# A change to a kernel

A Trainium2 kernel in raw Bass for eight cores. Each change is traced through the code before it is run; then its result is given, and at the end why.

## The inputs

From the reference program:

~~~python
D_MODEL = 1024
BATCH = 1
SEQ = 1024
DEPTH = 1
CHUNK = 64
N_MIXERS = 2
N_FOX = (DEPTH + N_MIXERS - 1) // N_MIXERS
N_S5 = DEPTH // N_MIXERS
FOX_HEADS = 16
FOX_HEAD_DIM = 64
FOX_WIDTH = FOX_HEADS * FOX_HEAD_DIM
Q_BLOCK = 128
FORGET_BIAS_INIT = 2.0
S5_WIDTH = D_MODEL
S5_GROUP = 16
S5_GROUPS = S5_WIDTH // S5_GROUP
S5_STATE = 64
DT_MIN = 1e-3
DT_MAX = 1e-1
PLE_DIM = 256
RMS_EPS = 1e-6
NEG_INF = -1e30
kernel_name = "fox_s5_interleaved_sandwich_ple"
~~~

The reference program's inputs, by name, type and shape, before any split over the cores:

~~~text
x: float32 [1, 1024, 1024]
p: float32 [1, 1, 1024, 256]
ln_pre: float32 [1, 1024]
ln_post: float32 [1, 1024]
fox_w_in: float32 [1, 1024, 4112]
fox_b_f: float32 [1, 16]
fox_w_out: float32 [1, 1024, 1024]
s5_w_in: float32 [0, 1024, 2048]
s5_lambda_re: float32 [0, 64, 64]
s5_lambda_im: float32 [0, 64, 64]
s5_log_dt: float32 [0, 64]
s5_b_re: float32 [0, 64, 64, 16]
s5_b_im: float32 [0, 64, 64, 16]
s5_c_re: float32 [0, 64, 16, 64]
s5_c_im: float32 [0, 64, 16, 64]
s5_d: float32 [0, 1024]
s5_w_glu: float32 [0, 1024, 1024]
s5_b_glu: float32 [0, 1024]
s5_w_out: float32 [0, 1024, 1024]
ple_w_proj: float32 [1, 256, 1024]
ple_w_gate: float32 [1, 1024, 1024]
ple_b_gate: float32 [1, 1024]
~~~

## The kernel

This version passes the check below. Parts that the changes do not touch are left out, as marked.

~~~python
from contextlib import ExitStack
import numpy as np
import concourse.bass as bass
from concourse import mybir
from concourse.alu_op_type import AluOpType as ALU
F32 = mybir.dt.float32
F32R = mybir.dt.float32r
ACT = mybir.ActivationFunctionType
CORES = 8
P = 128
D = 1024
T = 1024
KT = D // P
TT = T // P
HEADS = 16
HD = 64
PAIRS = HEADS // 2
OWN = P // CORES
PLE = 256
PK = PLE // P
EPS = 1e-6
NEG = -1e30
BIG = 3e38
HALF = 512
SCALE = HD ** -0.5
MMS = 3
S_HALF = (0, 0, 1)
M_HALF = (0, 1, 0)
CHUNK_HEADS = (5, 5, 6)
HEAD_AT = (0, 5, 10)
CHUNKS = len(CHUNK_HEADS)
CHUNK_W = [n * HD + (HEADS if c == 0 else 0) for c, n in enumerate(CHUNK_HEADS)]
FIRST_COLS, LATER_COLS = slice(0, CHUNK_W[0]), slice(CHUNK_W[0], 2 * CHUNK_W[0])
FIRST_PARTS = (slice(0, 2 * P), slice(2 * P, 4 * P), slice(4 * P, T))
WARM_UP = (8, 4)
FIRST_AT = tuple(part.start // P for part in FIRST_PARTS)
HEAD_X = KT + FIRST_PARTS[0].stop
HEAD_W = HEAD_X + CHUNK_W[0]
X_PARTS = [FIRST_PARTS] + [(slice(0, HALF), slice(HALF, T))] * 3 + [(slice(0, T),)] * (KT - 4)
STAGES = 4
BLOCK = 32
ROW_AT = 2 * (TT + 1)
KK = KT // 2
EARLY_END = KK + 1
UNITS = ([("V", c, i) for c in range(CHUNKS) for i in range(KK)]
# ... lines 46 to 50 left out
UNIT = {u: n for n, u in enumerate(UNITS)}
FIRST_K = UNIT["K", 1, 0]
def unit_width(u):
    kind, c, _ = UNITS[u]
    return 2 * CHUNK_W[c] if kind == "V" else D
FIRST_Q = UNIT["Q", 0, 0]
SPLIT_AT = (["A", "B", "kt1", "pt", "vs"] * len(UNITS))[:FIRST_K]
SPLIT_AT += ["A", "B", "xqt", "A", "w01", "B", "vc0", "A", "B", "vc1", "A", "vc2", "B", "kt0", "x0", "x1", "x3", "er"]
SPLIT_AT += [f"x{n}" for n in range(4, KT)] + ["A", "kt1", "w01"]
RAW_AT = [u % 3 if u < FIRST_Q else (0, 1, 2, "lp", "cb")[(u - FIRST_Q) % 5] if u < FIRST_K else 2 if u == FIRST_K
          else "in " + SPLIT_AT[u] for u in range(len(UNITS))]
def prior(places, u):
    before = [w for w in range(u) if places[w] == places[u]]
    return before[-1] if before else None
LO_DVE = [(kind == "V" and n < 2) or (u < FIRST_K and kind in "QZK" and u % 3 != 0)
          or (kind, n, i) in (("G", 0, 3), *(("G", 1, k) for k in range(KK))) for u, (kind, n, i) in enumerate(UNITS)]
def valid(kt):
    return P - OWN * kt
EARLY_KEYS = HALF // P
EARLY_AT = [sum(valid(j) for j in range(k)) for k in range(EARLY_KEYS + 1)]
EARLY_W = EARLY_AT[-1]
LATE_Q = valid(EARLY_KEYS)
STEPS = 3
LATE = 2
TURN_SEQ = (0, LATE, 1)
SB, A_BANK, B_BANK = 0, 7, 3
TB = [4] * (HEADS - 1) + [2]
LATE_TB = 5
OB = [6] * (HEADS - 1) + [0]
OT = 6
Q_BANK, Z_BANK = (2, 4), (5, 6)
Y_BANK, E_BANK, G_BANK, X1_BANK = (7, 1), (2, 3), (0, 4, 7), (5, 6, 1, 4)
P_TILE = 2
FINISH = (slice(0, HALF), slice(HALF, HALF + HALF // 2), slice(HALF + HALF // 2, D))
FILL = ([("K", p, h, k) for p in range(PAIRS) for h in range(2) for k in range(KT)]
        + [("Y", 0, h, k) for h in range(2) for k in range(KT - 2)])
LEAD = 4
def order():
    out, at = [], 0
    def fill(n):
        nonlocal at
        for f in FILL[at:at + n]:
            out.append(("fill", *f))
            if f[0] == "K" and f[3] == KT - 1:
                out.append(("k_drain", f[1], f[2]))
        at += n
    def split(*units):
        out.extend(("split", UNIT[u]) for u in units)
    def load(*units):
        out.extend(("load", UNIT[u]) for u in units)
    split(*(("Q", 1, i) for i in range(KK)))
    out += [("group", "Q", 0, k) for k in range(KT)] + [("q_drain", 0)]
    split(*(("Z", 0, i) for i in range(KK)))
    out += [("group", "Q", 1, k) for k in range(KT)] + [("q_drain", 1)]
    split(("K", 0, 0), *(("Z", 1, i) for i in range(KK)))
# ... lines 106 to 155 left out
    split(("Y", 0, 3))
    out += [("logits", pr), ("v_split", h1)]
    split(("Y", 1, 3))
    out += [("p_hi",), ("p_lo",)]
    split(("G", 0, 0))
    out += [("reduce", pr, j) for j in range(STEPS)] + [("top", pr)] + [("exp", pr, j) for j in TURN_SEQ]
    out += [("o_sum", h0 - 1), ("gate", h0 - 1)]
    fill(4)
    out += [("gate_turn", pr - 1), ("gate_split", pr - 1)]
    for j in TURN_SEQ:
        out += [("turn", pr, j), ("turn_split", pr, j)]
    fill(2)
    out += [("weigh", h0), ("fold", h0), ("sums", pr), ("weigh", h1), ("fold", h1)]
    split(("E", 0, 0), ("G", 0, 1))
    fill(1)
    out += [("o_sum", h0), ("gate", h0), ("o_sum", h1), ("gate", h1), ("bias_split",)]
    out += [("root_table",)]
    fill(1)
    out += [("fill", "Y", 0, 0, KT - 2), ("gate_turn", pr), ("gate_split", pr)]
    split(("G", 0, 2))
    out += [("fill", "Y", 0, 1, KT - 2)] + [("fill", "Y", 0, n, KT - 1) for n in range(2)]
    out += [("post_norm",), ("hi", UNIT["G", 0, 3])] + [("fill", "E", 0, n, k) for k in range(PK) for n in range(2)]
    out += [("x1_sum", 0), ("x1_turn", 0), ("x1_sum", 1), ("x1_turn", 1), ("y_late",), ("gate_bias",)]
    out += [("x1_split", 0), ("x1_sum", 2), ("x1_split", 1), ("x1_sum", 3), ("hi", UNIT["G", 1, 0]), ("lo", UNIT["G", 0, 3])]
    out += [("group", "G", 0, k) for k in range(2)] + [("x1_turn", 2), ("x1_turn", 3), ("x1_split", 2), ("x1_split", 3)]
    out += [("lo", UNIT["G", 1, 0])] + [("group", "G", 0, k) for k in range(2, KT)]
    split(*(("G", 1, i) for i in range(1, KK)))
    out += [("g_bias",)]
    out += [("sigmoid_table",), ("finish", 0)]
    for part in (1, 2):
        out += [("group", "G", part, k) for k in range(KT)] + [("finish", part)]
    return out
ORDER = order()
def build(nc, first, x_t, x_n, xq, xq_t, p_t, mask, w_units, f_bias, g_post, b_gate, scratch, rstd_row, out):
    with ExitStack() as ctx:
        def sb(name, shape, dt):
            return ctx.enter_context(nc.sbuf_tensor(name, shape, dt))
        def sem(name):
            return ctx.enter_context(nc.semaphore(name))
        vs = sb("vs", [P, 2, TT, 2, HD], F32R)
        qt = sb("qt", [P, 2, PAIRS, P], F32R)
        mask_sb = sb("mask_sb", [P, T], F32)
        pt = sb("pt", [P, 2 * D + 2 * P], F32R)
        sz = sb("sz", [P, D], F32)
        kw = sb("kw", [P, HALF], F32)
        ident = sb("ident", [P, P], F32)
        fold_ident = sb("fold_ident", [P, HD], F32)
        ones = sb("ones", [P, P], F32)
# ... lines 204 to 209 left out
        ycol = sb("ycol", [P, 7], F32)
# ... lines 211 to 216 left out
        def shared(name, shape):
            with nc.sbuf_tensor(name, shape, F32) as first:
                pass
            return first, sb(name + "_split", shape, F32R)
# ... lines 221 to 223 left out
        xqt_raw, xqt = shared("xqt", [P, 2, KT, P])
# ... lines 225 to 229 left out
        ps = ctx.enter_context(nc.psum_tensor("ps", [P, 8, HALF], F32))
        def f32(ap):
            return ap.bitcast(F32)
        def half(n):
            return slice(n * HALF, (n + 1) * HALF)
        def halves(ap):
            return ap[:, 0], ap[:, 1]
        def v_cols(pr):
            return v_w[:, :, pr * P:(pr + 1) * P]
# ... lines 239 to 250 left out
        def w_split(u, h):
            ap = split_place[SPLIT_AT[u]][h]
            return ap if len(ap.shape) == 3 else ap[:, 0:unit_width(u)]
        def w_cols(u, h, at, n):
            ap = split_place[SPLIT_AT[u]][h]
            return ap[:, at // P:(at + n) // P] if len(ap.shape) == 3 else ap[:, at:at + n]
        def w_raw(u):
            return raw_place[RAW_AT[u]][:, 0:unit_width(u)] if RAW_AT[u] in raw_place else place_raw[SPLIT_AT[u]]
# ... lines 259 to 269 left out
        x1, yg, work = v[:, 2], v[:, 3], v[:, 4]
# ... lines 271 to 292 left out
        (k_ready, x_free, k_whole, k_hi, k_lo, cb_masked, logits_ready, logits_set, probs_set, turned, pt_hi, pt_lo) = map(sem, (
            "k_ready", "x_free", "k_whole", "k_hi", "k_lo", "cb_masked", "logits_ready", "logits_set", "probs_set", "turned",
            "pt_hi", "pt_lo"))
        (q_blocked, top_set, sum_set) = map(sem, ("q_blocked", "top_set", "sum_set"))
        (vs_hi, vs_lo, pv_done, folded, rinv_set, o_summed, oz_set, oz_turned, oz_hi, oz_lo) = map(sem, (
            "vs_hi", "vs_lo", "pv_done", "folded", "rinv_set", "o_summed", "oz_set", "oz_turned", "oz_hi", "oz_lo"))
# ... lines 299 to 303 left out
        def lo_done(u):
            return (w_lo_dve if LO_DVE[u] else w_lo_pool), sum(LO_DVE[w] == LO_DVE[u] for w in range(u + 1))
        def loaded(u):
            return w_in[RAW_AT[u]], 16 * sum(RAW_AT[w] == RAW_AT[u] for w in range(u + 1))
        def turn_count(pr, j):
            return STEPS * pr + TURN_SEQ.index(j) + 1
        def x_pieces(k, i):
            return sum(len(parts) for parts in X_PARTS[1:k]) + i + 1
        def used(u):
            kind, n, i = UNITS[u]
            if kind == "K":
                return k_ready, 2 * n + 2
            if kind == "E" and n == PK - 1:
                return ple_ready, 2
            if kind != "E" and i == KK - 1:
                return (v_ready, (n + 1) * TT) if kind == "V" else ({"Q": q_ready, "Z": z_ready, "Y": y_ready, "G": g_ready}[kind], n + 1)
            inner = [w for w in range(u + 1) if UNITS[w][0] == "E" and UNITS[w][1] < PK - 1
                     or UNITS[w][0] not in "KE" and UNITS[w][2] < KK - 1]
            return w_used, len(inner)
        @block.sync
        def _(sp):
# ... lines 325 to 350 left out
            def x_tile_free(k):
                sp.wait_ge(*((x_free, k + 1) if k < KT - 1 else (k_ready, 2 * PAIRS)))
            def load_unit(u):
                before = prior(RAW_AT, u)
                if RAW_AT[u] not in raw_place:
                    place_free(u)
                elif before is not None:
                    sp.wait_ge(*lo_done(before))
                elif RAW_AT[u] in ("lp", "cb"):
                    sp.wait_ge(gate_dve, 6)
                raw, unit = w_raw(u), w_units[u, 0:P * unit_width(u)].rearrange("(p n) -> p n", p=P)
                if len(raw.shape) == 3:
                    unit = unit.rearrange("p (t n) -> p t n", t=TT)
                sp.dma_start(raw, unit).then_inc(w_in[RAW_AT[u]], 16)
            def load_bias(pr):
                for r in range(2):
                    if pr:
                        sp.wait_ge(logits_set, STEPS * (pr - 1) + r + 1)
                    sp.dma_start(cb_part[r], scratch[2 * pr + r:2 * pr + r + 1, half(0)].to_broadcast([P, HALF])).then_inc(cb_in[r], 16)
                if pr:
                    sp.wait_ge(logits_set, STEPS * pr)
                else:
                    sp.wait_ge(*lo_done(max(u for u in range(FIRST_K) if RAW_AT[u] == "cb")))
                for r in range(2):
                    sp.dma_start(cb_part[LATE][side[r]], scratch[2 * pr + r:2 * pr + r + 1, half(1)].to_broadcast([LATE_Q, HALF])
                                 ).then_inc(cb_in[LATE], 16)
            def load_rows(t):
                if t >= STAGES:
                    sp.wait_ge(squares, t - STAGES + 1)
                sp.dma_start(x_rows[t % STAGES], x_n[t]).then_inc(row_in[t % STAGES], 16)
            def load_piece(k, part, landed):
                sp.dma_start(v[:, k, part], x_t[k, P * part.start:P * part.stop].rearrange("(p n) -> p n", p=P)).then_inc(landed, 16)
# ... lines 383 to 422 left out
            for what, *a in ORDER:
# ... lines 424 to 435 left out
                if what == "late_load" and a[0] == "norm":
                    sp.wait_ge(logits_set, STEPS * PAIRS - 1)
                    sp.dma_start(g_post_b, g_post.to_broadcast([P, D])).then_inc(g_post_in, 16)
                    sp.wait_ge(logits_set, STEPS * PAIRS)
                    sp.dma_start(b_first, b_gate[:, half(0)].to_broadcast([P, HALF])).then_inc(b_in, 16)
            for n, part in enumerate(FINISH):
# ... lines 442 to 445 left out
        def _(pool):
            tt = nc.gpsimd.tensor_tensor
            def split_lo(u):
                if not LO_DVE[u]:
                    pool.wait_ge(w_hi, u + 1)
                    tt(w_split(u, 1), w_raw(u), f32(w_split(u, 0)), ALU.subtract).then_inc(w_lo_pool, 1)
            nc.gpsimd.memset(ident[:], 0.0).then_inc(zeros_set, 1)
            nc.gpsimd.memset(fold_ident[:], 0.0).then_inc(zeros_set, 1)
            nc.gpsimd.memset(f32(pt[:, 2 * D:]), 0.0).then_inc(zeros_set, 1)
            nc.gpsimd.memset(ones[:], 1.0).then_inc(const_set, 1)
            pool.wait_ge(zeros_set, 2)
            nc.gpsimd.affine_select(out=ident[:], in_=ident[:], compare_op=ALU.not_equal, fill=1.0, base=0,
                                    pattern=[[-1, P]], channel_multiplier=1).then_inc(const_set, 1)
            for r in range(2):
                pool.wait_ge(const_set, r + 2)
                nc.gpsimd.affine_select(out=fold_ident[:], in_=fold_ident[:], compare_op=ALU.not_equal, fill=1.0,
                                        base=-HD * r, pattern=[[-1, HD]], channel_multiplier=1).then_inc(const_set, 1)
            for u in range(FIRST_Q + KK):
                split_lo(u)
            for what, *a in ORDER:
                if what in ("split", "lo"):
                    split_lo(a[0])
                elif what == "mask":
                    pr, j = a
                    if pr == 0 and j == 0:
                        pool.wait_ge(mask_in, 16)
                    pool.wait_ge(cb_in[j], (32 if j == LATE else 16) * (pr + 1))
                    tt(cb_part[j], cb_part[j], mask_sb[:, half(j // LATE)], ALU.add).then_inc(cb_masked, 1)
                elif what == "p_lo":
                    pool.wait_ge(p_hi, 1)
                    tt(p_sp[1], p_raw, f32(p_sp[0]), ALU.subtract).then_inc(p_lo, 1)
                elif what == "v_split":
                    h = a[0]
                    pool.wait_ge(vs_hi, h + 1)
                    tt(vs[:, h % 2, :, 1, :], v[:, :, h * HD:(h + 1) * HD], f32(vs[:, h % 2, :, 0, :]),
                       ALU.subtract).then_inc(vs_lo, 1)
        @block.tensor
        def _(pe):
# ... lines 484 to 536 left out
            def group(kind, n, h, k):
# ... lines 538 to 542 left out
                pe.wait_ge(*lo_done(u))
                if kind == "Q" and first:
                    if h == 0:
                        pe.wait_ge(xqt_lo, 1)
                        pe.wait_ge(v_used_act, (CHUNKS - 1) * TT // 2 + Q_BANK[0] // 2 + 1)
                    else:
                        pe.wait_ge(v_used_dve, CHUNKS * TT // 2)
                        pe.wait_ge(v_used_act, CHUNKS * TT // 2)
                if kind == "K" and first and n:
                    pe.wait_ge(k_lo, 2 * n - 1 + h)
                if kind == "Y" and first:
                    if h == 0:
                        pe.wait_ge(k_lo, 2 * PAIRS - 1)
                    else:
                        pe.wait_ge(logits_set, STEPS * PAIRS - 1)
                if kind == "Y":
                    pe.wait_ge(oz_lo, k + 1)
                if kind == "E" and first:
                    pe.wait_ge(p_lo, 1)
                    pe.wait_ge(pt_lo, STEPS * PAIRS)
                if kind == "G":
                    pe.wait_ge(x1_lo, k // 2 + 1)
                for e in range(MMS):
                    s, m = S_HALF[e], M_HALF[e]
                    if kind == "K":
                        lhs, rhs = w_split(u, s)[:, k * P:(k + 1) * P], (xh, xl)[m][:, k, half(h)]
                    elif kind == "E":
                        lhs, rhs = p_sp[s][:, k], w_split(u, m)[:, half(h)]
                    else:
                        part = FINISH[h] if kind == "G" else slice(0, HALF)
                        n_cols = part.stop - part.start
                        lhs, rhs = (qt if kind == "Y" else xqt)[:, s, k], w_cols(u, m, k % 2 * HALF + part.start % HALF, n_cols)
                    to = ps[:, bank, 0:n_cols if kind in "QZYG" else HALF]
                    if len(rhs.shape) == 3:
                        to = to.rearrange("p (t n) -> p t n", n=P)
                    i = mm(to, lhs, rhs, start=(first and e == 0 and (kind != "G" or h < 2)), stop=(last and e == MMS - 1))
                ready = {"K": k_ready, "Y": y_ready, "E": ple_ready, "Q": q_ready, "Z": z_ready, "G": g_ready}[kind]
                if last:
                    i.then_inc(ready, 1)
                elif kind == "K" and n == PAIRS - 1 and h == 1:
                    i.then_inc(x_free, 1)
                elif h == 1 if kind == "E" else kind != "K" and k % 2 == 1 and h < 2:
                    i.then_inc(w_used, 1)
            for what, *a in ORDER:
# ... lines 587 to 596 left out
                elif what == "logits":
# ... lines 598 to 602 left out
                    if pr:
                        pe.wait_ge(logits_set, STEPS * pr)
                    for e in range(MMS):
                        for r in range(2):
# ... lines 607 to 617 left out
                elif what == "turn":
# ... lines 619 to 622 left out
                    elif j == LATE:
                        pe.wait_ge(pt_lo, STEPS * pr)
                    elif pr == PAIRS - 1 and j == 1:
                        pe.wait_ge(logits_set, STEPS * PAIRS)
                    else:
                        pe.wait_ge(pt_lo, STEPS * pr + j)
                    for key in range(EARLY_KEYS):
                        keys = slice(key * P, (key + 1) * P)
# ... lines 631 to 636 left out
                elif what == "weigh":
                    h = a[0]
                    pr, r = divmod(h, 2)
                    pe.wait_ge(pt_lo, STEPS * pr + 2 + r)
                    pe.wait_ge(vs_lo, h + 1)
                    if h == HEADS - 1:
                        pe.wait_ge(logits_set, STEPS * PAIRS)
                    elif h % 2:
                        pe.wait_ge(oz_set, h)
                    elif h:
                        pe.wait_ge(oz_lo, h // 2)
                    for key in range(TT):
                        if key < EARLY_KEYS:
# ... lines 650 to 652 left out
                            probs = pt_late[:, :, at:at + valid(key)]
                        m = mm(ps[:, OB[h], 0:2 * P].rearrange("p (h q) -> p h q", h=2)[:, :, 0:valid(key)],
                               vs[:, h % 2, key].rearrange("p h d -> p (h d)"), probs, start=(key == 0), stop=(key == TT - 1))
                    m.then_inc(pv_done, 1)
                elif what == "o_sum":
                    h = a[0]
                    pe.wait_ge(folded, h + 1)
                    at = 2 * P + h % 2 * HD
                    mm(ps[:, OB[h], at:at + HD], o_fold[:, h % 2], fold_ident[:], start=True, stop=True).then_inc(o_summed, 1)
                elif what == "gate_turn":
                    pr = a[0]
                    pe.wait_ge(oz_set, 2 * pr + 2)
                    turn(ps[:, OT, 3 * P:4 * P], oz[:], ident[:]).then_inc(oz_turned, 1)
                elif what == "gate_bias":
                    pe.wait_ge(bias_lo, 1)
                    pe.wait_ge(y_scaled, 1)
                    for row in (b_hi, b_lo):
                        mm(ps[:, G_BANK[2], 0:2 * P], one_row, row, start=(row is b_hi), stop=False)
                elif what == "x1_turn":
                    n = a[0]
                    pe.wait_ge(x1_set, n + 1)
                    pe.wait_ge(*((oz_lo, PAIRS), (oz_lo, PAIRS), (y_scaled, 2), (pt_lo, STEPS * PAIRS))[n])
                    for i in range(2):
                        m = turn(ps[:, X1_BANK[n], i * P:(i + 1) * P], x1[:, (2 * n + i) * P:(2 * n + i + 1) * P], ident[:])
                    m.then_inc(x1_turned, 1)
        @block.scalar
        def _(act):
            A = nc.scalar.activation
            def split_hi(u):
                act.wait_ge(*loaded(u))
                if u <= FIRST_K and prior(SPLIT_AT, u) is not None:
                    act.wait_ge(*used(prior(SPLIT_AT, u)))
                A(w_split(u, 0), w_raw(u), ACT.Copy).then_inc(w_hi, 1)
            def load_table(func):
                A(idle[:], ones[:, 0:1], func)
            act.wait_ge(const_set, 1)
            load_table(ACT.Sqrt)
            act.wait_ge(first_in, 16)
            A(xh[:, 0, FIRST_PARTS[0]], x0_first, ACT.Copy, scale=g_pre_sb[:, 0:1]).then_inc(x0_hi, 1)
            for part, landed in zip(FIRST_PARTS[1:], x0_in):
                act.wait_ge(landed, 16)
                A(xh[:, 0, part], v[:, 0, part], ACT.Copy, scale=g_pre_sb[:, 0:1]).then_inc(x0_hi, 1)
            act.wait_ge(*loaded(0))
            A(w_split(0, 0)[:, LATER_COLS], w_raw(0)[:, LATER_COLS], ACT.Copy).then_inc(w_hi, 1)
            for k in range(1, KT):
                for part, landed in zip(X_PARTS[k], x_in[k]):
                    act.wait_ge(landed, 16)
                    A(xh[:, k, part], v[:, k, part], ACT.Copy, scale=g_pre_sb[:, k:k + 1]).then_inc(x_hi, 1)
                if k % 2 == 0:
                    split_hi(k // 2)
            def square_rows(t):
                act.wait_ge(row_in[t % STAGES], 16 * (t // STAGES + 1))
                A(x_rows[t % STAGES], x_rows[t % STAGES], ACT.Square, accum_out=col[:, 0, t:t + 1]).then_inc(squares, 1)
# ... lines 706 to 709 left out
            for c in range(CHUNKS):
# ... lines 711 to 716 left out
                for t in range(0, TT, 2):
                    act.wait_ge(v_ready, c * TT + t + 1)
                    scale = col[:, 2, t:t + 1] if c else 1.0
                    if c == 0:
                        A(fl[:, t, :], ps[:, t, w:w + HEADS], ACT.Copy)
                    A(v[:, t, at:at + w], ps[:, t, 0:w], ACT.Copy, scale=scale).then_inc(v_used_act, 1)
                if c == 0:
                    for u in range(EARLY_END, 2 * KK):
# ... lines 725 to 729 left out
                    act.wait_ge(xq_scaled, 1)
                    A(xqt[:, 0].rearrange("p k n -> p (k n)"), xq_raw[:], ACT.Copy).then_inc(xqt_hi, 1)
                    act.wait_ge(col_dve, 1)
                    A(col[:, 3], col[:, 1], ACT.Sqrt).then_inc(col_act, 1)
                    load_table(ACT.Exp)
                if c == 1:
# ... lines 736 to 738 left out
                    act.wait_ge(gate_act, 1)
                    A(gate_work[3], gate_work[2], ACT.Ln, bias=1.0).then_inc(gate_act, 1)
            for what, *a in ORDER:
                if what in ("split", "hi"):
                    split_hi(a[0])
                elif what == "q_drain":
# ... lines 745 to 747 left out
                    act.wait_ge(q_ready, n + 1)
                    A(q_nat[:, half(n)], ps[:, Q_BANK[n]], ACT.Copy, scale=col[:, 2, TT:TT + 1]).then_inc(q_copied, 1)
                elif what == "q_split":
                    for n in range(2):
                        act.wait_ge(q_turned, n + 1)
                        A(qt[:, 0, 4 * n:4 * n + 4].rearrange("p i q -> p (i q)"), ps[:, n], ACT.Copy).then_inc(qt_hi, 1)
                elif what == "z_gate":
                    n = a[0]
                    act.wait_ge(z_ready, n + 1)
                    A(sz[:, half(n)], ps[:, Z_BANK[n]], ACT.Sigmoid, scale=col[:, 2, TT:TT + 1]).then_inc(z_sig, 1)
                elif what == "p_hi":
                    act.wait_ge(p_in, 16)
                    A(p_sp[0], p_raw, ACT.Copy).then_inc(p_hi, 1)
                elif what == "k_drain":
                    pr, n = a
                    act.wait_ge(k_whole, 2 * pr + n + 1)
                    A(kt_[:, pr % 2, 0, half(n)], ps[:, (A_BANK, B_BANK)[n]], ACT.Copy).then_inc(k_hi, 1)
                elif what == "v_split":
                    h = a[0]
                    if h >= 2:
                        act.wait_ge(pv_done, h - 1)
                    if h == 0:
                        act.wait_ge(v_used_dve, CHUNKS * TT // 2)
                        act.wait_ge(v_used_act, CHUNKS * TT // 2)
                        act.wait_ge(v_scaled, 2)
                    A(vs[:, h % 2, :, 0, :], v[:, :, h * HD:(h + 1) * HD], ACT.Copy).then_inc(vs_hi, 1)
                elif what == "q_block":
                    pr = a[0]
# ... lines 776 to 778 left out
                    else:
                        act.wait_ge(logits_ready, STEPS * pr)
                    for r in range(2):
                        A(q_blk[side[r], :, side[r]], f32(qt[side[r], :, pr, 0:LATE_Q]), ACT.Copy).then_inc(q_blocked, 1)
                elif what == "exp":
                    pr, j = a
                    act.wait_ge(top_set, 5 * pr + (5 if j == LATE else 3))
                    h = 2 * pr + j
                    top, total = ((late_max[:, pr:pr + 1], late_sum[:, pr, 0:1]) if j == LATE
                                  else (nmax[:, h:h + 1], rsum[:, h:h + 1]))
                    A(lp_part[j], lp_part[j], ACT.Exp, scale=-1.0, bias=top, accum_out=total).then_inc(probs_set, 1)
                elif what in ("root_table", "sigmoid_table"):
                    load_table(ACT.Sqrt if what == "root_table" else ACT.Sigmoid)
                elif what == "turn_split":
                    pr, j = a
                    act.wait_ge(turned, turn_count(pr, j))
                    if j == LATE:
                        if pr:
                            act.wait_ge(pv_done, 2 * pr)
                        A(pt_late[:, 0], ps[:, LATE_TB], ACT.Copy).then_inc(pt_hi, 1)
                    else:
                        if pr:
                            act.wait_ge(pv_done, 2 * pr + j - 1)
                        A(pt_early[j][:, 0], ps[:, TB[2 * pr + j], 0:EARLY_W], ACT.Copy).then_inc(pt_hi, 1)
                elif what == "gate_split":
                    pr = a[0]
                    act.wait_ge(oz_turned, pr + 1)
                    A(qt[:, 0, pr], ps[:, OT, 3 * P:4 * P], ACT.Copy).then_inc(oz_hi, 1)
                elif what == "post_norm":
                    for n in range(2):
                        act.wait_ge(y_ready, n + 1)
                        A(work[:, half(n)], ps[:, Y_BANK[n]], ACT.Square, scale=D ** -0.5, accum_out=ycol[:, n:n + 1]).then_inc(y_squared, 1)
                    act.wait_ge(ycol_dve, 1)
                    A(ycol[:, 3:4], ycol[:, 2:3], ACT.Sqrt).then_inc(ycol_act, 1)
                elif what == "x1_split":
                    n = a[0]
                    act.wait_ge(x1_turned, n + 1)
                    A(xqt[:, 0, 2 * n:2 * n + 2].rearrange("p k q -> p (k q)"), ps[:, X1_BANK[n], 0:2 * P], ACT.Copy).then_inc(x1_hi, 1)
                elif what == "finish":
                    n = a[0]
                    part = FINISH[n]
                    if n < 2:
                        act.wait_ge(g_biased, n + 1)
                        A(work[:, part], work[:, part], ACT.Sigmoid).then_inc(g_sig, 1)
                    else:
                        act.wait_ge(g_ready, n + 1)
                        A(work[:, part], ps[:, G_BANK[n], 0:part.stop - part.start], ACT.Sigmoid).then_inc(g_sig, 1)
        @block.vector
        def _(dve):
            tt, ts, stt = nc.vector.tensor_tensor, nc.vector.tensor_scalar, nc.vector.scalar_tensor_tensor
            def split_lo(u):
                if LO_DVE[u]:
                    dve.wait_ge(w_hi, u + 1)
                    tt(w_split(u, 1), w_raw(u), f32(w_split(u, 0)), ALU.subtract).then_inc(w_lo_dve, 1)
            def refine(mean, work_, factor, result, done, count, act_done):
                dve.wait_ge(act_done, 1)
                nc.vector.reciprocal(factor, work_).then_inc(done, 1)
                dve.wait_ge(done, count + 1)
                tt(work_, factor, factor, ALU.mult).then_inc(done, 1)
                dve.wait_ge(done, count + 2)
                tt(work_, work_, mean, ALU.mult).then_inc(done, 1)
                dve.wait_ge(done, count + 3)
                ts(work_, work_, -0.5, 1.5, ALU.mult, ALU.add).then_inc(done, 1)
                dve.wait_ge(done, count + 4)
                tt(result, factor, work_, ALU.mult).then_inc(done, 1)
                dve.wait_ge(done, count + 5)
            def x_rest(k, tokens, done, raw):
                stt(out=xl[:, k, tokens], in0=raw, scalar=g_pre_sb[:, k:k + 1], in1=f32(xh[:, k, tokens]),
                    op0=ALU.mult, op1=ALU.subtract).then_inc(done, 1)
            dve.wait_ge(first_in, 16)
            nc.vector.tensor_copy(w_split(0, 0)[:, FIRST_COLS], w0_first).then_inc(w0_hi, 1)
            dve.wait_ge(w0_hi, 1)
            tt(w_split(0, 1)[:, FIRST_COLS], w0_first, f32(w_split(0, 0)[:, FIRST_COLS]), ALU.subtract).then_inc(w0_lo, 1)
            for i, part in enumerate(FIRST_PARTS):
                dve.wait_ge(x0_hi, i + 1)
# ... lines 854 to 865 left out
            for c in range(CHUNKS):
# ... lines 867 to 869 left out
                if c == 1:
# ... lines 871 to 873 left out
                    v0 = v[:, :, 0:CHUNK_HEADS[0] * HD]
                    tt(fl[:], fl[:], rstd[:, :, None].to_broadcast([P, TT, HEADS]), ALU.mult).then_inc(v_scaled, 1)
                    tt(v0, v0, rstd[:, :, None].to_broadcast([P, TT, CHUNK_HEADS[0] * HD]), ALU.mult).then_inc(v_scaled, 1)
                for t in range(1, TT, 2):
                    dve.wait_ge(v_ready, c * TT + t + 1)
                    scale = col[:, 2, t:t + 1] if c else 1.0
                    if c == 0:
                        ts(fl[:, t, :], ps[:, t, w:w + HEADS], 1.0, None, ALU.mult)
                    ts(v[:, t, at:at + w], ps[:, t, 0:w], scale, None, ALU.mult).then_inc(v_used_dve, 1)
                if c == 0:
                    for u in range(EARLY_END, 2 * KK):
                        split_lo(u)
                    dve.wait_ge(xq_t_in, 16)
                    xq3 = xq_raw[:].rearrange("p (k n) -> p k n", k=KT)
                    tt(xq3, xq3, g_pre_sb[:, :, None].to_broadcast([P, KT, P]), ALU.mult).then_inc(xq_scaled, 1)
                    dve.wait_ge(xqt_hi, 1)
                    tt(xqt[:, 1].rearrange("p k n -> p (k n)"), xq_raw[:], f32(xqt[:, 0].rearrange("p k n -> p (k n)")),
                       ALU.subtract).then_inc(xqt_lo, 1)
                    dve.wait_ge(squares, TT)
                    dve.wait_ge(xq_squared, 1)
                    ts(col[:, 1], col[:, 0], 1.0 / D, EPS, ALU.mult, ALU.add).then_inc(col_dve, 1)
                    refine(col[:, 1], col[:, 3], col[:, 2], col[:, 2], col_dve, 1, col_act)
                    nc.vector.transpose(kw[:, 0:BLOCK], col[:].rearrange("p a b -> p (a b)")[:, 0:BLOCK]).then_inc(row_turned, 1)
                if c == 1:
                    w0, w1, w2, w3 = gate_work
                    dve.wait_ge(bf_in, 16)
                    dve.wait_ge(fl_turned, 1)
                    ts(w1, ps[0:HEADS, 0:2, :].rearrange("p b n -> p (b n)"), bf[:], None, ALU.add).then_inc(gate_dve, 1)
                    dve.wait_ge(gate_dve, 1)
                    stt(out=w2, in0=w1, scalar=-1.0, in1=w1, op0=ALU.mult, op1=ALU.min).then_inc(gate_dve, 1)
                    dve.wait_ge(gate_act, 2)
                    stt(out=w2, in0=w1, scalar=0.0, in1=w3, op0=ALU.min, op1=ALU.subtract).then_inc(gate_dve, 1)
                    nc.vector.memset(w0, 1.0).then_inc(gate_dve, 1)
                    dve.wait_ge(gate_dve, 4)
                    nc.vector.tensor_tensor_scan(w1, w0, w2, 0.0, ALU.mult, ALU.add).then_inc(gate_dve, 1)
                    dve.wait_ge(gate_dve, 5)
                    ts(w0, w1, -1.0 / SCALE, None, ALU.mult).then_inc(gate_dve, 1)
            for what, *a in ORDER:
                if what in ("split", "lo"):
                    split_lo(a[0])
                elif what == "q_split":
                    for n in range(2):
                        dve.wait_ge(qt_hi, n + 1)
                        rows = slice(4 * n, 4 * n + 4)
                        tt(qt[:, 1, rows].rearrange("p i q -> p (i q)"), ps[:, n],
                           f32(qt[:, 0, rows].rearrange("p i q -> p (i q)")), ALU.subtract).then_inc(qt_lo, 1)
                elif what == "z_gate":
                    n = a[0]
# ... lines 922 to 924 left out
                elif what == "k_drain":
# ... lines 926 to 930 left out
                    whole = ps[:, (A_BANK, B_BANK)[n]]
                    tt(whole, whole, rstd_b[:, half(n)], ALU.mult).then_inc(k_whole, 1)
                    dve.wait_ge(k_hi, i + 1)
                    tt(kt_[:, pr % 2, 1, half(n)], whole, f32(kt_[:, pr % 2, 0, half(n)]), ALU.subtract).then_inc(k_lo, 1)
                elif what == "reduce":
                    pr, j = a
                    dve.wait_ge(logits_ready, STEPS * pr + j + 1)
                    dve.wait_ge(cb_masked, STEPS * pr + j + 1)
                    if pr:
                        dve.wait_ge(turned, turn_count(pr - 1, j))
                    top = late_top[:, pr, 0:1] if j == LATE else nmax[:, 2 * pr + j:2 * pr + j + 1]
                    nc.vector.tensor_tensor_reduce(
                        out=lp_part[j], in0=ps[:, SB + j], in1=cb_part[j], scale=-SCALE, scalar=BIG,
                        op0=ALU.add, op1=ALU.min, accum_out=top).then_inc(logits_set, 1)
                elif what == "top":
                    pr = a[0]
                    dve.wait_ge(logits_set, STEPS * (pr + 1))
                    nc.vector.tensor_copy(late_top[side[0], pr, 1:2], late_top[side[1], pr, 0:1]).then_inc(top_set, 1)
                    dve.wait_ge(top_set, 5 * pr + 1)
                    for r in range(2):
                        head_top = nmax[side[0], 2 * pr + r:2 * pr + r + 1]
                        ts(head_top, head_top, late_top[side[0], pr, r:r + 1], None, ALU.min).then_inc(top_set, 1)
                    dve.wait_ge(top_set, 5 * pr + 3)
                    for r in range(2):
                        nc.vector.tensor_copy(late_max[side[r], pr:pr + 1], nmax[side[0], 2 * pr + r:2 * pr + r + 1]).then_inc(top_set, 1)
                elif what == "sums":
                    pr = a[0]
                    pair = slice(2 * pr, 2 * pr + 2)
                    dve.wait_ge(probs_set, STEPS * (pr + 1))
                    nc.vector.tensor_copy(late_sum[side[0], pr, 1:2], late_sum[side[1], pr, 0:1]).then_inc(sum_set, 1)
                    dve.wait_ge(sum_set, 3 * pr + 1)
                    for r in range(2):
                        head_sum = rsum[side[0], 2 * pr + r:2 * pr + r + 1]
                        ts(head_sum, head_sum, late_sum[side[0], pr, r:r + 1], None, ALU.add).then_inc(sum_set, 1)
                    dve.wait_ge(sum_set, 3 * pr + 3)
                    nc.vector.reciprocal(rinv[:, pair], rsum[:, pair]).then_inc(rinv_set, 1)
                elif what == "turn_split":
                    pr, j = a
                    dve.wait_ge(pt_hi, turn_count(pr, j))
                    if j == LATE:
                        tt(pt_late[:, 1], ps[:, LATE_TB], f32(pt_late[:, 0]), ALU.subtract).then_inc(pt_lo, 1)
                    else:
                        tt(pt_early[j][:, 1], ps[:, TB[2 * pr + j], 0:EARLY_W], f32(pt_early[j][:, 0]), ALU.subtract).then_inc(pt_lo, 1)
                elif what == "fold":
                    h = a[0]
# ... lines 976 to 978 left out
                    nc.vector.tensor_reduce(o_fold[:, h % 2], ps[:, OB[h], 0:2 * P].rearrange("p (h q) -> p q h", h=2),
                                            mybir.AxisListType.X, ALU.add).then_inc(folded, 1)
                elif what == "gate":
                    h = a[0]
                    dve.wait_ge(o_summed, h + 1)
                    dve.wait_ge(rinv_set, h // 2 + 1)
                    dve.wait_ge(z_gated, 2)
                    if h >= 2:
                        dve.wait_ge(oz_turned, h // 2)
                    at = 2 * P + h % 2 * HD
                    stt(out=oz[:, h % 2 * HD:(h % 2 + 1) * HD], in0=ps[:, OB[h], at:at + HD], scalar=rinv[:, h:h + 1],
                        in1=sz[:, h * HD:(h + 1) * HD], op0=ALU.mult, op1=ALU.mult).then_inc(oz_set, 1)
                elif what == "gate_split":
                    pr = a[0]
                    dve.wait_ge(oz_hi, pr + 1)
                    tt(qt[:, 1, pr], ps[:, OT, 3 * P:4 * P], f32(qt[:, 0, pr]), ALU.subtract).then_inc(oz_lo, 1)
                elif what == "post_norm":
                    dve.wait_ge(g_post_in, 16)
                    dve.wait_ge(y_squared, 1)
                    stt(out=yg[:, half(0)], in0=ps[:, Y_BANK[0]], scalar=-0.5, in1=g_post_b[:, half(0)],
                        op0=ALU.mult, op1=ALU.mult).then_inc(y_scaled, 1)
                    mean, root, inv, work_, factor = (ycol[:, i:i + 1] for i in range(2, 7))
                    dve.wait_ge(y_squared, 2)
                    ts(mean, ycol[:, 0:1], ycol[:, 1:2], EPS, ALU.add, ALU.add).then_inc(ycol_dve, 1)
                    dve.wait_ge(ycol_act, 1)
                    nc.vector.reciprocal(inv, root).then_inc(ycol_dve, 1)
                    dve.wait_ge(ycol_dve, 2)
                    stt(out=work_, in0=inv, scalar=mean, in1=inv, op0=ALU.mult, op1=ALU.mult).then_inc(ycol_dve, 1)
                    dve.wait_ge(ycol_dve, 3)
                    stt(out=factor, in0=work_, scalar=-3.0, in1=inv, op0=ALU.add, op1=ALU.mult).then_inc(ycol_dve, 1)
                    dve.wait_ge(ycol_dve, 4)
                elif what == "y_late":
                    stt(out=yg[:, half(1)], in0=ps[:, Y_BANK[1]], scalar=-0.5, in1=g_post_b[:, half(1)],
                        op0=ALU.mult, op1=ALU.mult).then_inc(y_scaled, 1)
                elif what == "bias_split":
                    dve.wait_ge(b_late_in, 16)
                    dve.wait_ge(logits_ready, STEPS * PAIRS)
                    nc.vector.tensor_copy(one_row, ones[0:1, :])
                    nc.vector.tensor_copy(b_hi, b_late[0:1, 2 * P:4 * P]).then_inc(bias_hi, 1)
                    dve.wait_ge(bias_hi, 1)
                    tt(b_lo, b_late[0:1, 2 * P:4 * P], f32(b_hi), ALU.subtract).then_inc(bias_lo, 1)
                elif what == "g_bias":
                    dve.wait_ge(g_ready, 1)
                    dve.wait_ge(b_in, 16)
                    tt(work[:, half(0)], ps[:, G_BANK[0]], b_first, ALU.add).then_inc(g_biased, 1)
                elif what == "x1_sum":
                    n = a[0]
                    if n == 0:
                        dve.wait_ge(xq_last_in, 16)
                    dve.wait_ge(y_scaled, n // 2 + 1)
                    part = slice(n * 2 * P, (n + 1) * 2 * P)
                    stt(out=x1[:, part], in0=yg[:, part], scalar=ycol[:, 6:7], in1=xq_last[:, part],
                        op0=ALU.mult, op1=ALU.add).then_inc(x1_set, 1)
                elif what == "x1_split":
                    n = a[0]
                    dve.wait_ge(x1_hi, n + 1)
                    rows = slice(2 * n, 2 * n + 2)
                    tt(xqt[:, 1, rows].rearrange("p k q -> p (k q)"), ps[:, X1_BANK[n], 0:2 * P],
                       f32(xqt[:, 0, rows].rearrange("p k q -> p (k q)")), ALU.subtract).then_inc(x1_lo, 1)
                elif what == "finish":
                    n = a[0]
                    dve.wait_ge(ple_ready, 2)
                    part = FINISH[n]
                    if n == 1:
                        dve.wait_ge(g_ready, 2)
                        tt(work[:, part], ps[:, G_BANK[1], 0:part.stop - part.start], b_late[:, part.start - HALF:part.stop - HALF],
                           ALU.add).then_inc(g_biased, 1)
                    cols = slice(part.start % HALF, (part.stop - 1) % HALF + 1)
                    dve.wait_ge(g_sig, n + 1)
                    tt(yg[:, part], ps[:, E_BANK[min(n, 1)], cols], work[:, part], ALU.mult).then_inc(g_mul, 1)
                    dve.wait_ge(g_mul, n + 1)
                    tt(yg[:, part], yg[:, part], x1[:, part], ALU.add).then_inc(g_add, 1)
def own_tokens(core):
    p = np.arange(P)
    return (TT - 1 - p // OWN) * P + OWN * core + p % OWN
def late_rows_twice(mask):
    late = mask[:LATE_Q, HALF:]
    return np.ascontiguousarray(np.concatenate([mask[:, :HALF], np.concatenate([late, late])], axis=1))
def lay_out_units(w_in, w_out, w_gate, w_ple):
    wq, wk, wv, wz, wf = np.split(w_in, [D, 2 * D, 3 * D, 4 * D], axis=1)
# ... lines 1059 to 1078 left out
def lay_out_x(x):
    tiles = x.T.reshape(KT, P, T)
    return np.stack([np.concatenate([tile[:, part].ravel() for part in parts]) for tile, parts in zip(tiles, X_PARTS)])
def kernel(**inputs):
# ... lines 1083 to 1098 left out
    for core in range(CORES):
# ... lines 1100 to 1108 left out
    aps = {n: nc.dram_tensor(n, v.shape, F32, kind="ExternalInput").ap() for n, v in cores[0].items()}
    scratch = nc.dram_tensor("scratch", (HEADS, T), F32, kind="Internal").ap()
    rstd_row = nc.dram_tensor("rstd_row", (TT, P), F32, kind="Internal").ap()
    out = nc.dram_tensor("out", (P, D), F32, kind="ExternalOutput").ap()
# ... lines 1113 to 1115 left out
    for core in range(CORES):
# ... lines 1117 to 1119 left out
~~~

## The check

Each version is built for the chip and then run in the instruction-level simulator with its race detector on. The run must end, and the outputs must be finite and agree with the reference within bounds. A version can fail by a data race, a semaphore race, a deadlock, NaN or inf, wrong values, a read of memory that it has not written, or a refusal by the build. The simulator fills memory that was never written with NaN and refuses most reads of bytes that still belong to an earlier tile. The race detector takes semaphore waits and drains, with what follows from them, as order. Queue order serves between TensorE's matmuls and transposes, except in the row-tile case below; on another engine it does not order a compute instruction's write after an earlier compute instruction's read, whatever the distance. It also counts as data races, when nothing orders them, two engines on one PSUM bank and 32-partition quadrant, reads included; two matmuls from different row tiles of one tiling mode into one bank and quadrant; and two Pool instructions in which different Q7 cores both read or both write the same 16 partitions, the cores being counted from each operand's start partition. A wait on an engine's compute instruction covers its earlier compute instructions. Most reads of SBUF or PSUM bytes last written under another tensor's name are refused, padding included.

## Change 1, to the kernel above

~~~diff
--- before.py
+++ after.py
@@ -79,8 +79,9 @@
 OB = [6] * (HEADS - 1) + [0]
 OT = 6
 Q_BANK, Z_BANK = (2, 4), (5, 6)
-Y_BANK, E_BANK, G_BANK, X1_BANK = (7, 1), (2, 3), (0, 4, 7), (5, 6, 1, 4)
+Y_BANK, E_BANK, G_BANK, X1_BANK = (7, 1), (2, 3), (0, 4, 7), (5, 6, 4, 1, 5)
 P_TILE = 2
+X1_PARTS = (slice(0, P), slice(P, 2 * P), *(slice(n * 2 * P, (n + 1) * 2 * P) for n in range(1, 4)))
 FINISH = (slice(0, HALF), slice(HALF, HALF + HALF // 2), slice(HALF + HALF // 2, D))
 FILL = ([("K", p, h, k) for p in range(PAIRS) for h in range(2) for k in range(KT)]
         + [("Y", 0, h, k) for h in range(2) for k in range(KT - 2)])
@@ -174,12 +175,14 @@
     out += [("fill", "Y", 0, 0, KT - 2), ("gate_turn", pr), ("gate_split", pr)]
     split(("G", 0, 2))
     out += [("fill", "Y", 0, 1, KT - 2)] + [("fill", "Y", 0, n, KT - 1) for n in range(2)]
-    out += [("post_norm",), ("hi", UNIT["G", 0, 3])] + [("fill", "E", 0, n, k) for k in range(PK) for n in range(2)]
-    out += [("x1_sum", 0), ("x1_turn", 0), ("x1_sum", 1), ("x1_turn", 1), ("y_late",), ("gate_bias",)]
-    out += [("x1_split", 0), ("x1_sum", 2), ("x1_split", 1), ("x1_sum", 3), ("hi", UNIT["G", 1, 0]), ("lo", UNIT["G", 0, 3])]
-    out += [("group", "G", 0, k) for k in range(2)] + [("x1_turn", 2), ("x1_turn", 3), ("x1_split", 2), ("x1_split", 3)]
-    out += [("lo", UNIT["G", 1, 0])] + [("group", "G", 0, k) for k in range(2, KT)]
-    split(*(("G", 1, i) for i in range(1, KK)))
+    e_fill = [("fill", "E", 0, n, k) for k in range(PK) for n in range(2)]
+    out += [("post_norm",), ("hi", UNIT["G", 0, 3])] + e_fill[:-1]
+    out += [("x1_sum", 0), ("x1_turn", 0), ("x1_sum", 1), ("x1_turn", 1), e_fill[-1], ("x1_sum", 2), ("x1_turn", 2), ("gate_bias",)]
+    out += [("x1_split", 0), ("x1_split", 1), ("y_late",), ("x1_split", 2), ("x1_sum", 3), ("x1_sum", 4)]
+    out += [("hi", UNIT["G", 1, 0]), ("hi", UNIT["G", 1, 1]), ("lo", UNIT["G", 0, 3])] + [("group", "G", 0, k) for k in range(3)]
+    out += [("x1_turn", 3), ("x1_turn", 4), ("x1_split", 3), ("x1_split", 4), ("lo", UNIT["G", 1, 0]), ("lo", UNIT["G", 1, 1])]
+    out += [("group", "G", 0, k) for k in range(3, KT)]
+    split(("G", 1, 2), ("G", 1, 3))
     out += [("g_bias",)]
     out += [("sigmoid_table",), ("finish", 0)]
     for part in (1, 2):
@@ -561,7 +564,7 @@
                     pe.wait_ge(p_lo, 1)
                     pe.wait_ge(pt_lo, STEPS * PAIRS)
                 if kind == "G":
-                    pe.wait_ge(x1_lo, k // 2 + 1)
+                    pe.wait_ge(x1_lo, k // 2 + 2 if k else 1)
                 for e in range(MMS):
                     s, m = S_HALF[e], M_HALF[e]
                     if kind == "K":
@@ -671,9 +674,10 @@
                 elif what == "x1_turn":
                     n = a[0]
                     pe.wait_ge(x1_set, n + 1)
-                    pe.wait_ge(*((oz_lo, PAIRS), (oz_lo, PAIRS), (y_scaled, 2), (pt_lo, STEPS * PAIRS))[n])
-                    for i in range(2):
-                        m = turn(ps[:, X1_BANK[n], i * P:(i + 1) * P], x1[:, (2 * n + i) * P:(2 * n + i + 1) * P], ident[:])
+                    pe.wait_ge(*((oz_lo, PAIRS), (oz_lo, PAIRS), (pt_lo, STEPS * PAIRS), (y_scaled, 2), (x1_lo, 1))[n])
+                    for at in range(X1_PARTS[n].start, X1_PARTS[n].stop, P):
+                        to = at - X1_PARTS[n].start
+                        m = turn(ps[:, X1_BANK[n], to:to + P], x1[:, at:at + P], ident[:])
                     m.then_inc(x1_turned, 1)
         @block.scalar
         def _(act):
@@ -808,12 +812,14 @@
                     for n in range(2):
                         act.wait_ge(y_ready, n + 1)
                         A(work[:, half(n)], ps[:, Y_BANK[n]], ACT.Square, scale=D ** -0.5, accum_out=ycol[:, n:n + 1]).then_inc(y_squared, 1)
+                    act.wait_ge(y_squared, 2)
                     act.wait_ge(ycol_dve, 1)
-                    A(ycol[:, 3:4], ycol[:, 2:3], ACT.Sqrt).then_inc(ycol_act, 1)
+                    A(ycol[:, 3:4], ycol[:, 1:2], ACT.Sqrt, bias=ycol[:, 0:1]).then_inc(ycol_act, 1)
                 elif what == "x1_split":
                     n = a[0]
                     act.wait_ge(x1_turned, n + 1)
-                    A(xqt[:, 0, 2 * n:2 * n + 2].rearrange("p k q -> p (k q)"), ps[:, X1_BANK[n], 0:2 * P], ACT.Copy).then_inc(x1_hi, 1)
+                    part = X1_PARTS[n]
+                    A(xqt[:, 0].rearrange("p k q -> p (k q)")[:, part], ps[:, X1_BANK[n], 0:part.stop - part.start], ACT.Copy).then_inc(x1_hi, 1)
                 elif what == "finish":
                     n = a[0]
                     part = FINISH[n]
@@ -998,15 +1004,16 @@
                     stt(out=yg[:, half(0)], in0=ps[:, Y_BANK[0]], scalar=-0.5, in1=g_post_b[:, half(0)],
                         op0=ALU.mult, op1=ALU.mult).then_inc(y_scaled, 1)
                     mean, root, inv, work_, factor = (ycol[:, i:i + 1] for i in range(2, 7))
+                    ts(ycol[:, 0:1], ycol[:, 0:1], EPS, None, ALU.add).then_inc(ycol_dve, 1)
                     dve.wait_ge(y_squared, 2)
-                    ts(mean, ycol[:, 0:1], ycol[:, 1:2], EPS, ALU.add, ALU.add).then_inc(ycol_dve, 1)
+                    ts(mean, ycol[:, 1:2], ycol[:, 0:1], None, ALU.add).then_inc(ycol_dve, 1)
                     dve.wait_ge(ycol_act, 1)
                     nc.vector.reciprocal(inv, root).then_inc(ycol_dve, 1)
-                    dve.wait_ge(ycol_dve, 2)
+                    dve.wait_ge(ycol_dve, 3)
                     stt(out=work_, in0=inv, scalar=mean, in1=inv, op0=ALU.mult, op1=ALU.mult).then_inc(ycol_dve, 1)
-                    dve.wait_ge(ycol_dve, 3)
+                    dve.wait_ge(ycol_dve, 4)
                     stt(out=factor, in0=work_, scalar=-3.0, in1=inv, op0=ALU.add, op1=ALU.mult).then_inc(ycol_dve, 1)
-                    dve.wait_ge(ycol_dve, 4)
+                    dve.wait_ge(ycol_dve, 5)
                 elif what == "y_late":
                     stt(out=yg[:, half(1)], in0=ps[:, Y_BANK[1]], scalar=-0.5, in1=g_post_b[:, half(1)],
                         op0=ALU.mult, op1=ALU.mult).then_inc(y_scaled, 1)
@@ -1025,16 +1032,16 @@
                     n = a[0]
                     if n == 0:
                         dve.wait_ge(xq_last_in, 16)
-                    dve.wait_ge(y_scaled, n // 2 + 1)
-                    part = slice(n * 2 * P, (n + 1) * 2 * P)
+                    dve.wait_ge(y_scaled, 1 if n < 3 else 2)
+                    part = X1_PARTS[n]
                     stt(out=x1[:, part], in0=yg[:, part], scalar=ycol[:, 6:7], in1=xq_last[:, part],
                         op0=ALU.mult, op1=ALU.add).then_inc(x1_set, 1)
                 elif what == "x1_split":
                     n = a[0]
                     dve.wait_ge(x1_hi, n + 1)
-                    rows = slice(2 * n, 2 * n + 2)
-                    tt(xqt[:, 1, rows].rearrange("p k q -> p (k q)"), ps[:, X1_BANK[n], 0:2 * P],
-                       f32(xqt[:, 0, rows].rearrange("p k q -> p (k q)")), ALU.subtract).then_inc(x1_lo, 1)
+                    part = X1_PARTS[n]
+                    hi, lo = (xqt[:, s].rearrange("p k q -> p (k q)")[:, part] for s in range(2))
+                    tt(lo, ps[:, X1_BANK[n], 0:part.stop - part.start], f32(hi), ALU.subtract).then_inc(x1_lo, 1)
                 elif what == "finish":
                     n = a[0]
                     dve.wait_ge(ple_ready, 2)
~~~

### Trace

1. Hunks, in order.
   - Constants: `X1_BANK` becomes (5, 6, 4, 1, 5). `X1_PARTS` is 0:128, 128:256, 256:512, 512:768, 768:1024.
   - `order`: the last E fill moves behind two turns, there are five x1 parts, `y_late` moves later, `("hi"/"lo", G 1 1)` moves earlier, and three G k-steps run before the later turns.
   - PE group G: the `x1_lo` threshold becomes `k // 2 + 2 if k else 1`.
   - PE `x1_turn`: new bank waits and a column loop.
   - ACT `post_norm`: the wait `y_squared` 2 is added, and Sqrt reads `ycol[:, 1:2]` with bias `ycol[:, 0:1]`.
   - ACT `x1_split`: the slice comes from `X1_PARTS`.
   - DVE `post_norm`: a new in-place add of EPS into `ycol[:, 0:1]`, a new form of the mean, and `ycol_dve` thresholds raised by one.
   - DVE `x1_sum` and `x1_split`: new parts, and a new `y_scaled` threshold.

2. G thresholds against parts. k=0 needs columns 0:128, which is part 0, and waits for 1. k=1 waits for 2 (part 1). k=2 and k=3 wait for 3 (part 2, 256:512). k=4 and k=5 wait for 4 (512:768). k=6 and k=7 wait for 5. For G parts 1 and 2 the k=0 threshold is weak, but PE has already passed `x1_lo` 5 in G part 0, k=7. Every operand column is covered.

3. Bank 5 for turn 0: could the last late turn still be being read? PE waits `oz_lo` 8. The DVE instruction behind it, `gate_split` of pair 7, follows the DVE read of `LATE_TB`, and that read waited on `pt_hi`, so ACT's read is covered too. Bank 6 for turn 1 holds the `gate_turn` result, whose DVE reader is exactly the one that raises `oz_lo` to 8, after `oz_hi`. Both are clean.

4. Bank 4 for turn 2: the last earlier user is head 14's turn, since `TB` is 4 for heads 0 to 14. The wait is `(pt_lo, STEPS * PAIRS)` = 24, which is every turn split, and each of those follows its `pt_hi`. Later, `G_BANK[1]` = 4 is written by G part 1. Could that meet split 2's reads? G part 0 at k=7 waited for `x1_lo` 5, so split 2 on DVE, and on ACT before it, has finished. The start flag clears the bank only after that.

5. Bank 1 for turn 3: it is `Y_BANK[1]`, read by ACT's second Square and by `y_late`. The wait is `y_scaled` 2. `y_late` runs after DVE waited `y_squared` 2, so both readers are ordered. Bank 5 again for turn 4: the wait `x1_lo` 1 covers the DVE read of part 0, and through `x1_hi` 1 the ACT read.

6. `gate_bias` writes bank 7 with only `y_scaled` 1 behind it, now ahead of `y_late`. Bank 7 is `Y_BANK[0]`. Its readers are ACT's first Square (`y_squared` 1, awaited by DVE) and the DVE stt that makes `y_scaled` 1. `y_late` reads bank 1, not 7. No conflict.

7. Do the queues deadlock?
   - DVE runs sums 0, 1, 2, then split 0, split 1, `y_late`, split 2, sums 3 and 4, lo G03, splits 3 and 4.
   - PE runs turn 0, turn 1, the last E fill, turn 2, the bias rows, G k=0..2, turn 3, turn 4.
   - ACT runs splits 0, 1, 2, hi G10, hi G11, splits 3 and 4.
   - Split n needs turn n, which needs sum n. For n ≤ 2 all three sums precede any split on DVE. G k=2 needs `x1_lo` 3, which does not depend on PE beyond turn 2. Turn 3 needs sum 3 and `y_late`, both free. Turn 4 needs `x1_set` 5 and `x1_lo` 1. No cycle appears.
   - `x1_set`, `x1_turned`, `x1_hi` and `x1_lo` each reach 5.

8. Weight splits: is the counting order kept? `w_hi` runs G03, G10, G11, G12, G13, in unit order. `w_lo_dve` runs G03, G10, G11, then G12 and G13 through `split`, also in order. The raw data of G11 sits in its own place A. `place_free` and some load lines are left out, but the preceding A user, unit K 7 0, has its PE groups ahead of this point, so hi G11 does not wait on later PE work as far as can be seen.

9. `x1_sum` thresholds: parts 0 to 2 lie in columns 0:512, which only the first stt (`y_scaled` 1) fills. Parts 3 and 4 wait for 2. The factor `ycol[:, 6:7]` is behind the closing `ycol_dve` 5. Five increments exist: EPS add 1, mean 2, reciprocal 3, `work_` 4, factor 5. The waits 3, 4, 5 match them.

10. ACT's Sqrt reads `ycol[:, 0:1]` as bias and `ycol[:, 1:2]` as input. The bias needs the EPS add, which gives `ycol_dve` 1, and `act.wait_ge(ycol_dve, 1)` covers that. The input needs ACT's own accumulator output, and `act.wait_ge(y_squared, 2)` covers that. The value is sqrt(s1 + s0 + EPS), the same as before. A [P,1] bias is legal.

11. DVE's mean: who orders its read of `ycol[:, 0:1]`? The lines are:
   - `ts(ycol[:, 0:1], ycol[:, 0:1], EPS, None, ALU.add).then_inc(ycol_dve, 1)`
   - `dve.wait_ge(y_squared, 2)`
   - `ts(mean, ycol[:, 1:2], ycol[:, 0:1], None, ALU.add).then_inc(ycol_dve, 1)`

   The second ts takes as per-partition scalar the column that the previous DVE instruction writes. The only wait between them is on `y_squared`, raised by ACT's Squares. Does `y_squared` 2 imply that the EPS add has ended? ACT issues both Squares after waiting on `y_ready` only, and its `ycol_dve` wait comes after both. So 2 can be reached before the EPS add starts. DVE never waits for `ycol_dve` 1 before the mean.

12. Does VectorE queue order serve for this write-then-read? The Trainium skill's VectorE page says the DRAIN does not make a same-engine read after write safe: a [P,1] statistic used as the next op's scalar operand was read stale without a semaphore. It adds that an intervening DVE op removed it, but a wait is sequencer work and no op stands between the two. Elsewhere the kernel waits on its own counter at such places, as in `refine` (`count + 2`, `count + 3`) and in `ycol_dve` 3, 4, 5. Here the write and the read of the same 4 bytes per partition have no edge.

13. The remaining reuse of ycol: the EPS add overwrites `ycol[:, 0:1]` after ACT's accumulator write, under the earlier `dve.wait_ge(y_squared, 1)`, and nothing later rewrites it. `mean` is read by `work_` behind `ycol_dve` 3. Only the read in step 11 is open.

14. Weighing: banks, thresholds and counts all close. The unordered scalar read of `ycol[:, 0:1]` exists on every schedule, since no semaphore path joins the two ts instructions. Should it be executed stale, the error would be EPS alone and too small to fail on value, so the detector is what should stop it. The forecast is a data race on `ycol` in SBUF between two adjacent VectorE instructions. The remaining doubt is whether the detector orders a write before the next read on one engine.

Verdict before the run: it fails with a data race (chance of passing: 14 in 100).

### Result

The version failed with a data race.

~~~text
RaceCondition: Single-core race (core 0)
READ(ycol) without proper synchronization with prior op WRITE(ycol) which is DVE instruction #292, but this READ is only synchronized with DVE instructions through #290.
Prior Instruction I-3560 : DVE TensorScalarPtr out=[dt.float32@ycol_set:[[7, 128], [1, 1]]] in=[dt.float32@ycol_set:[[7, 128], [1, 1]], 0.000001] op0=AluOpType.add reverse0=False op1=AluOpType.bypass reverse1=False apply_transpose=False is_tensor_scalar_addr=False is_scalar_tensor_tensor=False is_tensor_tensor_scan=False negate_second_output=False  update:S[ycol_dve]++1
Current Instruction I-3562 : DVE TensorScalarPtr wait:S[y_squared]>=2 out=[dt.float32@ycol_set+2:[[7, 128], [1, 1]]] in=[dt.float32@ycol_set+1:[[7, 128], [1, 1]], dt.float32@ycol_set:[[7, 128], [1, 1]]] op0=AluOpType.add reverse0=False op1=AluOpType.bypass reverse1=False apply_transpose=False is_tensor_scalar_addr=False is_scalar_tensor_tensor=False is_tensor_tensor_scan=False negate_second_output=False  update:S[ycol_dve]++1
~~~

## Trying a fix

Steps 11 and 12 found this fault: DVE #292, the EPS add, writes `ycol[:, 0:1]`, and the mean reads it while synchronized with DVE only through #290, since its one wait, `y_squared` 2, comes from ACT. A repair can supply a wait for `ycol_dve` 1 before the mean.

~~~diff
--- before.py
+++ after.py
@@ -1007,4 +1007,5 @@
                     ts(ycol[:, 0:1], ycol[:, 0:1], EPS, None, ALU.add).then_inc(ycol_dve, 1)
                     dve.wait_ge(y_squared, 2)
+                    dve.wait_ge(ycol_dve, 1)
                     ts(mean, ycol[:, 1:2], ycol[:, 0:1], None, ALU.add).then_inc(ycol_dve, 1)
                     dve.wait_ge(ycol_act, 1)
~~~

The new wait orders the mean's scalar read after the EPS add. It cannot block, because that add precedes it on DVE and needs only `y_squared` 1. No count moves: `ycol_dve` still ends at 5, and ACT's wait for 1 keeps its meaning. The remaining risk is a second fault that the first one hid, in the reused banks 5, 4 and 1 or in a left-out line about the early split of unit G 1 1. Chance of passing: 82 in 100.

The patched version passed the check.

The run confirms that the added wait is enough under the check; the patched version was not run on a chip. The patch cures the fault and keeps all of the change. It orders the mean after the EPS add. One correction to the forecast: the add does not need "only `y_squared` 1", because `dve.wait_ge(g_post_in, 16)` also stands before it on DVE. The printed code shows no other place to mend.

## Why change 1 failed

On VectorE, a read of what an earlier instruction wrote needs a semaphore wait or a drain that covers that write. The rule comes from the check's statement and the message; the Trainium skill's VectorE page agrees that two adjacent instructions with no semaphore between them can read stale. Before the change one `ts` read both columns, which ACT had written, behind `y_squared` 2, and took EPS as an immediate. A chip is exposed too when `y_squared` is already 2; a stale read would drop only EPS from `mean`, an effect that was not run.

The trace in hindsight. The forecast of a data race was right. Steps 11 and 12 decided it, and they hold. The result settles the doubt in step 14: the detector does object to a write followed by an unsynchronized read on VectorE. Step 8 rested partly on `place_free` and load lines left out; the pass of the patched version supports its conclusion in the simulator, as it does the bank, threshold and deadlock checks of steps 2 to 7.

To carry over. When a VectorE instruction reads what an earlier one writes, as when one instruction is split in two, check for a drain or for a wait on the increment of the writer or of a later VectorE compute instruction; a wait on another engine's semaphore serves only if that engine's increment is ordered after the write.
